# A change to a kernel

A Trainium2 kernel in raw Bass. Each change is traced through the code before it is run; then its result is given, and at the end why.

## The inputs

From the reference program:

~~~python
D_MODEL = 2048
BATCH = 1
SEQ = 256
DEPTH = 2
N_MIXERS = 2
POOL_WINDOWS = (2, 4, 8, 16)
N_POOL_GROUPS = 4
POOL_GROUP_DIM = D_MODEL // N_POOL_GROUPS
ATTN_PATTERNS = ((128, 1), (512, 4), (2048, 16))
N_ATTN_GROUPS = 3
HEAD_DIM = 128
N_SLOTS = 8
GROUP_WIDTH = N_SLOTS * HEAD_DIM
QKV_WIDTH = 3 * N_ATTN_GROUPS * GROUP_WIDTH
BLOCK = 128
N_TOTAL_HEADS = N_ATTN_GROUPS * N_SLOTS
D_FF = 4 * D_MODEL
LN_EPS = 1e-5
DEEPNORM_ALPHA = (2 * DEPTH) ** 0.25
DEEPNORM_BETA = (8 * DEPTH) ** -0.25
N_POOL_LAYERS = (DEPTH + 1) // 2
N_ATTN_LAYERS = DEPTH // 2
DEPTH_2 = 1
MIX_WIDTH = D_MODEL
SSM_WIDTH = MIX_WIDTH // 2
SSM_GROUP = 16
SSM_GROUPS = SSM_WIDTH // SSM_GROUP
SSM_STATE = 64
DT_MIN = 1e-3
DT_MAX = 1e-1
QK_NOPE_DIM = 128
QK_ROPE_DIM = 64
V_HEAD_DIM = 128
MLA_WIDTH = MIX_WIDTH - SSM_WIDTH
MLA_HEADS = MLA_WIDTH // V_HEAD_DIM
Q_LORA_RANK = D_MODEL // 4
KV_LORA_RANK = D_MODEL // 8
ROPE_THETA = 10000.0
Q_BLOCK = 128
CONV_WIDTH = 3
RMS_EPS = 1e-6
def setup_inputs(seed=0):
    out = dict(first_inputs(seed))
    for name, value in second_inputs(seed + 1).items():
        if name != "x":
            out[name + "_2"] = value
    return out
def setup_inputs(seed=0):
    import zlib
    import numpy as np
    out = dict(_drawn_inputs(seed))
    spreads = {}
    factors = {'attn_norm_w_2': 3.322,
     'ssm_lambda_re_2': 200.0,
     'ssm_lambda_im_2': 32.088,
     'ssm_log_dt_2': 35.856,
     'ssm_b_re_2': 44.576,
     'ssm_b_im_2': 45.088,
     'ssm_c_re_2': 44.448,
     'ssm_c_im_2': 44.68,
     'ssm_b_glu_2': 3.357}
    for name, (base, spread) in spreads.items():
        noise = np.random.default_rng([zlib.crc32(name.encode()), seed]).standard_normal(out[name].shape)
        drawn = base * np.exp(spread * noise) if base else spread * noise
        out[name] = __import__('jax').numpy.asarray(drawn.astype(out[name].dtype))
    for name, factor in factors.items():
        out[name] = (out[name] * factor).astype(out[name].dtype)
    return out
~~~

## The kernel

This version passes the check below. Parts that the changes do not touch are left out, as marked.

~~~python
from contextlib import ExitStack
import concourse.bass as bass
from concourse import mybir
F32 = mybir.dt.float32
F32R = mybir.dt.float32r
I32 = mybir.dt.int32
ALU = mybir.AluOpType
ACT = mybir.ActivationFunctionType
AX = mybir.AxisListType
P = 128
T = 256
D = 2048
# ... lines 13 to 16 left out
SLOTS = 4
CW = 2048
# ... lines 19 to 91 left out
W_PARTS = ((0, 0, 1), (0, 1, 2), (0, 2, 3), (0, 3, 4), (1, 0, 2), (1, 2, 4), (2, 0, 2), (2, 2, 4), (3, 0, 2), (3, 2, 4))
ENDS = [n for n, (_, _, j1) in enumerate(W_PARTS) if j1 == 4]
INNER = {n: i for i, n in enumerate(n for n in range(len(W_PARTS)) if n not in ENDS)}
# ... lines 95 to 115 left out
        self.eng, self.sem, self.n, self.it, self.per = eng, sem, 0, None, 0
# ... lines 117 to 125 left out
        self.it, self.per, self.start = it, per, self.n
    def leave(self, times):
        assert self.n - self.start == self.per, (self.n - self.start, self.per)
        self.it = None
        self.n = self.start + self.per * times
def build(nc, x_t, x_rows, gain_rows, weights, ssm_compact, ssm_skip, features, consts, dist_table, ssm_lam, positions, out):
    with ExitStack() as ctx:
        def sem(name):
            return ctx.enter_context(nc.semaphore(name))
# ... lines 135 to 162 left out
        raw = sb("raw", [P, SLOTS, CW])
        whi = sb("whi", [P, SLOTS, CW], F32R)
# ... lines 165 to 201 left out
        v_rows = at("v_rows", 56, [P, V_SLOTS, 2, HD])
        score = at("score", 64, [P, N_GROUPS, 384])
        prob_t = at("prob_t", 68.5, [P, N_GROUPS, 384])
        qk_turns = at("qk_turns", 86, [P, 2, 512])
        heads_buf = (score, prob_t)
        dist = at("dist", 73.5, [P, N_GROUPS, 384])
        b_wide = at("b_wide", 78, [P, 2, 2, STEP, 32])
        c_wide = at("c_wide", 80, [P, 2, 2, STEP + 1, 32])
        job_tmp = at("job_tmp", 82.5, [P, 2, 2, STEP + 1, 16])
        drive_out = at("drive_out", 84, [P, 2, 2, P])
        drive_turns = at("drive_turns", 36, [P, 4, STEP, 32])
        inner_out = at("inner_out", 86, [P, 2, P])
        lag_out = at("lag_out", 87, [P, 2, P])
        compact = at("compact", 88, [P, 2, 4, 16])
        b_lag = at("b_lag", 88.5, [P, 2, STEP, 32])
        c_lag = at("c_lag", 89.5, [P, 2, STEP, 32])
        state = at("state", 32, [P, 2, PAIRS, ROUND + T // STEP])
        u_step = at("u_step", 50, [P, PAIRS, T // STEP])
        mix_in = at("mix_in", 58, [P, 7, T])
        drive_tab = at("drive_tab", 65, [P, 3, 8, 2, P])
        read_tab = at("read_tab", 65, [P, 16, 3, P])
        scan_room = at("scan_room", 89, [P, 784])
        scan_tmp = scan_room[:, 0:588].rearrange("p (k n) -> p k n", k=2)
        rest_tmp = scan_room[:, 588:784].rearrange("p (k n) -> p k n", k=2)
        cq_hi = at("cq_hi", 0, [P, 4, T], F32R)
        cq_lo = at("cq_lo", 4, [P, 4, T], F32R)
        ckv_hi = at("ckv_hi", 8, [P, 2, T], F32R)
        ckv_lo = at("ckv_lo", 10, [P, 2, T], F32R)
        m_io = at("m_io", 12, [P, 2, 3, T])
        q_tmp = at("q_tmp", 12, [P, 4, T])
        kv_tmp = at("kv_tmp", 18, [P, 2, T])
        y_mix = at("y_mix", 24, [P, 8, T])
        m_prob_buf = at("m_prob_buf", 58, [P, 384])
        m_turned_buf = at("m_turned_buf", 59.5, [P, 384])
        k_rope = at("k_rope", 61, [P, 2, T])
        k_waved = at("k_waved", 64, [P, T])
        mla_out = at("mla_out", 50, [P, 8, T])
        gelu_hi = at("gelu_hi", 73, [P, 8, T], F32R)
        gelu_lo = at("gelu_lo", 81, [P, 8, T], F32R)
        gate_out = at("gate_out", 32, [P, 8, T])
        ssm_tmp = at("ssm_tmp", 40, [P, 8, T])
        ssm_hi = at("ssm_hi", 65, [P, 8, T], F32R)
        ssm_lo = at("ssm_lo", 32, [P, 8, T], F32R)
        mla_sum = at("mla_sum", 46, [P, T])
        mla_square = at("mla_square", 47, [P, T])
        v_all = [at(f"v_all{i}", k, [P, 512]) for i, k in enumerate((18, 20, 22, 63))]
        mla_std, mla_rstd = row_square, std[:, 0:2]
        mla_hi = at("mla_hi", 73, [P, 8, T], F32R)
        mla_lo = at("mla_lo", 81, [P, 8, T], F32R)
        ps = ctx.enter_context(nc.psum_tensor("ps", [P, 8, 512], F32))
        drive_dram = nc.dram_tensor("drive_tables", (PAIRS, P, 2 * P), F32, kind="Internal").ap()
        read_dram = nc.dram_tensor("read_tables", (PAIRS, P, 3 * P), F32, kind="Internal").ap()
        def half(bank, h):
            return ps[:, bank, h * T:(h + 1) * T]
        def group_ps(g):
            return block_ps((0, 1, 0, 3)[g])
        def block_ps(b):
            return ps[:, 2 * b:2 * b + 2, :].rearrange("p b (h t) -> p (b h) t", t=T)
        def wait_used(eng, q, s=SLOTS - 1):
            eng.wait_ge(chunk_used, q * SLOTS + (SLOTS + s + 1))
        def up_quad(q0, g, per):
            return q0 if isinstance(g, int) and g == 0 else g * per + (q0 - 1)
        def m_buf(slot, a, b):
            return m_io[:, slot % 2, a:b, :].rearrange("p a t -> p (a t)")
        def fcol(name, i):
            return feat[:, bass.ds(FEAT[name] + i, 1)]
        def ccol(name, a=0, n=None, rows=P):
            n = dict(CONSTS)[name] - a if n is None else n
            return const[0:rows, CONST[name] + a:CONST[name] + a + n]
        landed = [sem(f"landed{i}") for i in range(SLOTS)]
        hi_ready, lo_ready, chunk_used = sem("hi_ready"), sem("lo_ready"), sem("chunk_used")
        x_landed = [sem(f"x_landed{i}") for i in range(len(X_PARTS))]
        piece_landed = [sem(f"piece_landed{i}") for i in range(6)]
        piece_hi, piece_lo, pool_made, pool_turned, half_placed = (
            sem(n) for n in ("piece_hi", "piece_lo", "pool_made", "pool_turned", "half_placed"))
        const_landed, feat_landed, dist_landed, lam_landed, out_landed = sem("const_landed"), sem("feat_landed"), sem("dist_landed"), sem("lam_landed"), sem("out_landed")
        ones_ready = sem("ones_ready")
        x_hi_ready, x_lo_ready, resid_landed, resid_ready = sem("x_hi_ready"), sem("x_lo_ready"), sem("resid_landed"), sem("resid_ready")
        tail_done, tok_var, tok_std, tok_xc, tok_turned, tok_y, x_scaled, row_used = (
            sem(n) for n in ("tail_done", "tok_var", "tok_std", "tok_xc", "tok_turned", "tok_y", "x_scaled", "row_used"))
        rows_landed = {n: sem("rows_landed_" + n) for n in ("mix0", "mlp0", "mix1", "mlp1", "final")}
        rows_biased, rows_squared, first_rstd = sem("rows_biased"), sem("rows_squared"), sem("first_rstd")
        block_free, early_ready = sem("block_free"), sem("early_ready")
        final_gained, final_rstd, final_scaled = sem("final_gained"), sem("final_rstd"), sem("final_scaled")
        down_free = sem("down_free")
        up_made, up_turned, up_moved = sem("up_made"), sem("up_turned"), sem("up_moved")
        rows_made, rows_staged, rows_turned = sem("rows_made"), sem("rows_staged"), sem("rows_turned")
        hidden_ready, hidden_hi, hidden_lo = sem("hidden_ready"), sem("hidden_hi"), sem("hidden_lo")
        conv_start, conv_done, sig_ready = sem("conv_start"), sem("conv_done"), sem("sig_ready")
        pad_ready, summed, pooled, pooled_hi, pooled_lo = (sem(n) for n in ("pad_ready", "summed", "pooled", "pooled_hi", "pooled_lo"))
        y_hi, y_lo, powers_ready = sem("y_hi"), sem("y_lo"), sem("powers_ready")
        norm_sq, norm_var, norm_std, norm_y, norm_hi, norm_lo = (
            sem(n) for n in ("norm_sq", "norm_var", "norm_std", "norm_y", "norm_hi", "norm_lo"))
        qk_made, qk_turned, qk_moved, v_ready = (sem(n) for n in ("qk_made", "qk_turned", "qk_moved", "v_ready"))
        scores_done, shift_ready, exp_done, prob_ready = sem("scores_done"), sem("shift_ready"), sem("exp_done"), sem("prob_ready")
        prob_turned, turned, turned_copied, head_done, head_hi, head_lo = (
            sem(n) for n in ("prob_turned", "turned", "turned_copied", "head_done", "head_hi", "head_lo"))
        compact_landed, skip_landed, job_ready, job_turned, job_lags, job_copied, lags_copied, inner_ready, reads_stored, drive_stored, inner_stored = (
            sem(n) for n in ("compact_landed", "skip_landed", "job_ready", "job_turned", "job_lags", "job_copied", "lags_copied",
                             "inner_ready", "reads_stored", "drive_stored", "inner_stored"))
        drive_landed = [sem(f"drive_landed{i}") for i in range(3)]
        read_landed, fill_free = sem("read_landed"), sem("fill_free")
        angles_ready, trig_ready, table_ready = sem("angles_ready"), sem("trig_ready"), sem("table_ready")
        drive_done, state_copied, scan_done, scan_rest_done, y_done, y_ready = (
            sem(n) for n in ("drive_done", "state_copied", "scan_done", "scan_rest_done", "y_done", "y_ready"))
        x_tail_free, mla_sq, mla_var, mla_root = sem("x_tail_free"), sem("mla_sq"), sem("mla_var"), sem("mla_root")
        ssm_sq, ssm_var, ssm_root, ssm_high, ssm_low, y_other = (sem(n) for n in ("ssm_sq", "ssm_var", "ssm_root", "ssm_high", "ssm_low", "y_other"))
        gelu_ready, gelu_hi_ready, gelu_lo_ready, glu_sig, gated = (
            sem(n) for n in ("gelu_ready", "gelu_hi_ready", "gelu_lo_ready", "glu_sig", "gated"))
        v_made, v_copied = sem("v_made"), sem("v_copied")
        m_q, m_q_copied, m_kv_copied, k_wave_ready, rope_done, rope_ready, m_score, m_shift, m_exp, m_prob, m_turned, m_pt, m_out, m_out_copied = (
            sem(n) for n in ("m_q", "m_q_copied", "m_kv_copied", "k_wave_ready", "rope_done", "rope_ready", "m_score", "m_shift", "m_exp", "m_prob",
                             "m_turned", "m_pt", "m_out", "m_out_copied"))
        act_steps, dve_steps, pool_steps = sem("act_steps"), sem("dve_steps"), sem("pool_steps")
        source = {"q": [(block_free, 2 + BLOCK["proj"] + 3)], "kv": [(block_free, 2 + BLOCK["proj"] + 4)]}
        def norm_tmp(name):
            return {"q": q_tmp, "kv": kv_tmp}[name][:]
        def norm_ps(name):
            return half({"q": 0, "kv": 1}[name], 0)
        def down_ps(nb):
            return ps[:, 4 + 2 * (nb % 2):6 + 2 * (nb % 2), :]
        def fill_bank(kind, nb):
            n = FILL[kind, nb]
            return 0 if n == 5 else 2 if n >= 6 and n % 2 == 0 else 6
        def rows_of(a, nb):
            return a[:, :, 512 * nb:512 * nb + 512]
        def row_block(a, tt, nb):
            return a[:, tt, 512 * nb:512 * nb + 512]
        def load_x(eng, n):
            k0, k1 = X_PARTS[n]
            a, b = (k % 4 * T for k in (k0, k1 - 1))
            eng.dma_start(x_in[:, k0:k1, :], x_t[k0 // 4, :, a:b + T].rearrange("p (n t) -> p n t", t=T)).then_inc(x_landed[n], 16)
        def load_part(eng, n):
            s, j0, j1 = W_PARTS[n]
            c = slice(512 * j0, 512 * j1)
            eng.dma_start(raw[:, s, c], weights[s, :, c]).then_inc(landed[s] if n in ENDS else piece_landed[INNER[n]], 16)
        def place_squares(op, b, rows, rest):
            u = u_pad[:, b, :, PAD:PAD + T]
            for i in rows:
                for j in range(4):
                    part = pool_turns[32 * i:32 * i + 32].rearrange("p t (k q c) -> p q t k c", q=4, c=32)[:, j]
                    to = u[32 * j:32 * j + 32].rearrange("p k (t i c) -> p i t k c", t=2, c=32)[:, i]
                    ins = op(to, part, *rest)
            return ins
        block = ctx.enter_context(nc.Block())
        def scan_view(pairs):
# ... lines 348 to 405 left out
        def _(sp):
            def load(q, s, width=CW):
                sp.wait_ge(lo_ready, q * SLOTS + (s + 1))
                sp.dma_start(raw[:, s, 0:width],
# ... lines 410 to 491 left out
        def _(act):
            step = Steps(act, act_steps)
            def hi1(q, s, width=CW):
                act.wait_ge(landed[s], q * 16 + 16)
                act.wait_ge(chunk_used, q * SLOTS + (s + 1))
                act.activation(whi[:, s, 0:width], raw[:, s, 0:width], ACT.Copy).then_inc(hi_ready, 1)
# ... lines 498 to 597 left out
                ins.then_inc(lags_copied, 1)
                act.wait_ge(drive_stored, j * 16 + 16)
                act.wait_ge(job_turned, j + 2)
                if last:
                    ins = act.activation(drive_out[:].rearrange("p e r c -> p (e r c)"), ps[:, 2, :], ACT.Copy)
                else:
                    for i in range(4):
                        for k in range(STEP):
                            ins = act.activation(drive_out[32 * k:32 * k + 32, :, :, 32 * i:32 * i + 32].rearrange("p e r c -> p (e r) c"),
                                                 drive_turns[32 * i:32 * i + 32, :, k, :], ACT.Copy)
                ins.then_inc(job_copied, 1)
                act.wait_ge(job_copied, j + 2)
                act.dma_start(drive_dram[pairs].rearrange("e p c -> p e c"), drive_out[:].rearrange("p e r c -> p e (r c)")).then_inc(drive_stored, 16)
            def inner_store(j):
                act.wait_ge(inner_ready, j + 1)
                act.dma_start(read_dram[bass.ds(j * 2, 2), :, 2 * P:3 * P].rearrange("e p c -> p e c"), inner_out[:]).then_inc(inner_stored, 16)
            def mlp(name, tables=False):
                q0, h0 = QUAD[name], HIDDEN[name]
                n = FF // HID
                def activate(g):
                    if not (isinstance(g, int) and g == 0):
                        act.wait_ge(hidden_lo, g + h0)
                    move_up(g + UP[name], hid, up_turns, ACT.Relu)
                    act.activation(hid[:], hid[:], ACT.Square).then_inc(hidden_ready, 1)
                def split(g, last=False):
                    act.wait_ge(hidden_ready, g + (h0 + 1))
                    if not last and not (isinstance(g, int) and g == 0):
                        wait_used(act, g * 2 + q0)
                    act.activation(last_hi[:] if last else hid_hi[:], hid[:], ACT.Copy).then_inc(hidden_hi, 1)
                hi4(q0 + 1)
                activate(0)
                split(0)
                with act.Fori(0, n - 2) as g:
                    hi4(g * 2 + (q0 + 2))
                    activate(g + 1)
                    for s in range(SLOTS):
                        if tables and s == 2:
                            table_out(g)
                        hi1(g * 2 + (q0 + 3), s)
                    split(g + 1)
                    if tables:
                        inner_store(g)
                hi4(q0 + 2 * n - 2)
                activate(n - 1)
                split(n - 1, True)
                for s in range(SLOTS):
                    if tables and s == 2:
                        table_out(n - 2)
                    hi1(q0 + 2 * n - 1, s)
                if name == "mlp1":
                    act.wait_ge(landed[2], QUAD["mixer"] * 16 + 16)
                    act.activation(early_hi[:], raw[:, 2, :], ACT.Copy).then_inc(early_ready, 1)
                if tables:
                    inner_store(n - 2)
                    row_sqrt(name, 0, "ln_eps")
                    table_out(JOBS - 1, True)
                    inner_store(n - 1)
            load_x(act, 0)
            for n in (1, 3):
                load_part(act, n)
            def x_high(n):
                k0, k1 = X_PARTS[n]
                act.wait_ge(x_landed[n], 16)
                act.activation(xhi[:, k0:k1, :], x_in[:, k0:k1, :], ACT.Copy).then_inc(x_hi_ready, 1)
            def part_high(n):
                s, j0, j1 = W_PARTS[n]
                c = slice(512 * j0, 512 * j1)
                act.wait_ge(landed[s] if n in ENDS else piece_landed[INNER[n]], 16)
                act.activation(whi[:, s, c], raw[:, s, c], ACT.Copy).then_inc(hi_ready if n in ENDS else piece_hi, 1)
# ... lines 667 to 673 stand in the diff
            act.wait_ge(pad_ready, 1)
            def place_u(b):
                act.wait_ge(pool_turned, 2 * b + 2)
                place_squares(act.activation, b, range(2) if b == 3 else range(4), (ACT.Copy,)).then_inc(half_placed if b == 3 else block_free, 1)
            def pooled_high(g):
                act.wait_ge(pooled, g + 1)
                if g >= 3:
                    wait_used(act, QUAD["pool_group"], g - 3)
                act.activation(pool_hi[g % 3][:], win_a[:, :, PAD:PAD + T] if (4 - g) % 2 else win_b[:, :, PAD:PAD + T],
                               ACT.Copy).then_inc(pooled_hi, 1)
            def mixed_high(g):
                grp = 3 - g
                act.wait_ge(block_free, 2 + BLOCK["pool_group"] + g + 1)
                act.activation(xhi[:, 4 * grp:4 * grp + 4, :], u_pad[:, g, :, PAD:PAD + T], ACT.Copy).then_inc(y_hi, 1)
                hi1(QUAD["pool_out"], g)
            for s in range(3):
                hi1(1, s)
            place_u(0)
            hi1(1, 3)
            for s in range(3):
                hi1(2, s)
            pooled_high(0)
            hi1(2, 3)
            place_u(1)
            scale_resid(0)
            hi1(3, 0)
            hi1(3, 1)
            scale_resid(1)
            hi1(3, 2)
            pooled_high(1)
            hi1(3, 3)
            place_u(2)
            g0 = QUAD["pool_group"]
            hi1(g0, 0)
            hi1(g0, 1)
            hi1(g0, 2)
            pooled_high(2)
            place_u(3)
            hi1(g0, 3)
            act.wait_ge(half_placed, 1)
            act.wait_ge(block_free, 6)
            load_compact(0)
            pooled_high(3)
            mixed_high(0)
            mixed_high(1)
            mixed_high(2)
            mixed_high(3)
            act.wait_ge(lam_landed, 32)
            act.activation(par[:, 0, :], lam[:, 2, :], ACT.Exp).then_inc(trig_ready, 1)
            hi4(QUAD["pool_out"] + 1)
            act.wait_ge(angles_ready, 1)
            act.activation(par[:, 1, :], par[:, 1, :], ACT.Exp).then_inc(trig_ready, 1)
            act.wait_ge(angles_ready, 3)
            act.activation(par[:, 2, :], par[:, 2, :], ACT.Sin)
            act.activation(par[:, 3, :], par[:, 3, :], ACT.Sin).then_inc(trig_ready, 1)
            hi4(QUAD["pool_out"] + 2)
            act.wait_ge(angles_ready, 4)
            act.activation(rope_wave[:], rope_wave[:], ACT.Sin, scale=ccol("sign")).then_inc(trig_ready, 1)
            hi4(QUAD["pool_out"] + 3)
            act.wait_ge(const_landed, 16)
            act.wait_ge(feat_landed, 16)
            tail("mix0", "ln_eps", y_x, QUAD["mlp0"])
            mlp("mlp0", True)
            tail("mlp0", "ln_eps", y_x, QUAD["attn"])
            def copy_v(b):
                n, bank = 4 * VALUES[b] % V_SLOTS, 2 * (b % 2)
                wait_used(act, QUAD["attn"] + b)
                act.activation(v_rows[:, n:n + 4].rearrange("p n t d -> p t n d"), ps[:, bank:bank + 2, :].rearrange("p t (n d) -> p t n d", d=HD),
                               ACT.Copy).then_inc(v_ready, 1)
# ... lines 743 to 1105 left out
        def _(dve):
            step = Steps(dve, dve_steps)
            def lo1(q, s, width=CW):
                dve.wait_ge(hi_ready, q * SLOTS + (s + 1))
                dve.tensor_tensor(wlo[:, s, 0:width], raw[:, s, 0:width], whi[:, s, 0:width].bitcast(F32),
# ... lines 1111 to 1184 left out
            def tail(name, last, sem_, base, y, q, widths=(CW,) * 4, none=False, scale=None):
# ... lines 1186 to 1200 left out
                elif n == 2:
# ... lines 1202 to 1263 left out
                wait_used(dve, q, nb)
                add_rows(nb, 4 + 2 * (nb % 2), down_free, 2)
            def mlp(name, tables=False):
                q0, h0 = QUAD[name], HIDDEN[name]
                n = FF // HID
                def split(g, hi=hid_hi, lo=hid_lo):
                    dve.wait_ge(hidden_hi, g + (h0 + 1))
                    dve.tensor_tensor(lo[:], hid[:], hi[:].bitcast(F32), ALU.subtract).then_inc(hidden_lo, 1)
                def turn_job(j):
                    dve.wait_ge(job_ready, j + 1)
                    dve.wait_ge(job_copied, j + 1)
                    dve.transpose(drive_turns[:].rearrange("p a k c -> p (a k c)"), b_wide[:].rearrange("p e r k c -> p (e r k c)")).then_inc(job_turned, 1)
                u0 = UP[name]
                lo4_first(q0, up_turns, u0)
                rescale("mix" + name[-1])
                split(0)
                lo4_turn(q0 + 2, up_turns, u0 + 1, q0 + 1, 2, u0 + 1)
                if tables:
                    turn_job(0)
                lo4_add(q0 + 3, q0 + 2)
                split(1)
                with dve.Fori(1, n - 2) as g:
                    lo4_turn(g * 2 + (q0 + 2), up_turns, g + (u0 + 1), g * 2 + (q0 + 1), 0, g + (u0 + 1))
                    if tables:
                        turn_job(g)
                    lo4_add(g * 2 + (q0 + 3), g * 2 + (q0 + 2))
                    split(g + 1)
                q = q0 + 2 * n - 2
                lo4_turn(q, up_turns, u0 + n - 1, q - 1, 0, u0 + n - 1)
                add_down(q, 0)
                split(n - 1, last_hi, last_lo)
                lo1(q + 1, 0)
                for s in range(1, SLOTS):
                    if tables and s == 1:
                        turn_job(n - 2)
                    add_down(q, s)
                    lo1(q + 1, s)
            dve.sem_inc(lo_ready, SLOTS)
            dve.memset(ones[:], 1.0).then_inc(ones_ready, 1)
            dve.memset(win_a[:, :, 0:PAD], 0.0)
            dve.memset(win_b[:, :, 0:PAD], 0.0)
            dve.memset(u_pad[:, :, :, 0:PAD].rearrange("p a n t -> p (a n) t"), 0.0).then_inc(pad_ready, 1)
            def op(out_, a, b_, o):
                step(dve.tensor_tensor(out_, a, b_, o))
                step.settle()
            def reduce_angle(out_, angle, tmp, turns, quarter, right):
                def ts(o, a, s1, s2, o1, o2=ALU.bypass):
                    step(dve.tensor_scalar(o, a, s1, s2, o1, o2) if s2 is not None else dve.tensor_scalar(o, a, s1, None, o1))
                    step.settle()
                two_pi = TWO_PI
                c1 = 6.28125
                c2 = 0.0019350051879882812
                c3 = two_pi - c1 - c2
                magic = 12582912.0
                ts(tmp, angle, turns, quarter, ALU.mult, ALU.add)
                ts(tmp, tmp, magic, None, ALU.add)
                ts(tmp, tmp, magic, None, ALU.subtract)
                for n, c in enumerate((c1, c2, c3)):
                    step(dve.scalar_tensor_tensor(out=out_, in0=tmp, scalar=-c, in1=angle if n == 0 else out_, op0=ALU.mult, op1=ALU.add))
                    step.settle()
                ts(out_, out_, right, None, ALU.add)
                ts(out_, out_, 3.1415925, -3.1415925, ALU.min, ALU.max)
            def x_low_first(n):
                k0, k1 = X_PARTS[n]
                dve.wait_ge(x_hi_ready, n + 1)
                dve.tensor_tensor(xlo[:, k0:k1, :], x_in[:, k0:k1, :], xhi[:, k0:k1, :].bitcast(F32), ALU.subtract).then_inc(x_lo_ready, 1)
            def part_low(n):
                s, j0, j1 = W_PARTS[n]
                c = slice(512 * j0, 512 * j1)
                if n in ENDS:
                    dve.wait_ge(hi_ready, s + 1)
                else:
                    dve.wait_ge(piece_hi, INNER[n] + 1)
                dve.tensor_tensor(wlo[:, s, c], raw[:, s, c], whi[:, s, c].bitcast(F32),
                                  ALU.subtract).then_inc(lo_ready if n in ENDS else piece_lo, 1)
            def turn_u(b):
                if b:
                    dve.wait_ge(block_free, 2 + b)
                for tt in range(2):
                    if tt == 0:
                        dve.wait_ge(pool_made, b + 1)
                    else:
                        wait_used(dve, b)
                    dve.transpose(pool_turns[:, tt, :], ps[:, 2 * (b % 2) + tt, :]).then_inc(pool_turned, 1)
# ... lines 1348 to 1353 stand in the diff
                part_low(n)
            lr, li, dt = lam[:, 0, :], lam[:, 1, :], par[:, 0, :]
            lo1(1, 0)
            lo1(1, 1)
            turn_u(0)
            lo1(1, 2)
            lo1(1, 3)
            lo1(2, 0)
            a_re, na_im, z_re, nz_im, z_im = c_pow[:, 0, 1, :], c_pow[:, 2, 1, :], *(z_pow[:, i, STEP - 1, :] for i in range(3))
            n_re, den, a_im = (par[:, i, :] for i in (4, 5, 6))
            tmp = par[:, 0, :]
            def first_angles():
                dve.wait_ge(trig_ready, 1)
                op(par[:, 1, :], lr, dt, ALU.mult)
                dve.sem_inc(angles_ready, 1)
                op(par[:, 4, :], li, dt, ALU.mult)
                reduce_angle(par[:, 2, :], par[:, 4, :], par[:, 5, :], 1.0 / TWO_PI, 0.0, 0.0)
                dve.sem_inc(angles_ready, 1)
                reduce_angle(par[:, 3, :], par[:, 4, :], par[:, 5, :], 1.0 / TWO_PI, 0.25, TWO_PI / 4)
                dve.sem_inc(angles_ready, 1)
            def parameters():
                dve.wait_ge(trig_ready, 3)
                op(a_re, par[:, 1, :], par[:, 3, :], ALU.mult)
                op(a_im, par[:, 1, :], par[:, 2, :], ALU.mult)
                step(dve.tensor_scalar(n_re, a_re, 1.0, None, ALU.subtract))
                step.settle()
                op(den, lr, lr, ALU.mult)
                op(tmp, li, li, ALU.mult)
                op(den, den, tmp, ALU.add)
                op(z_re, n_re, lr, ALU.mult)
                op(tmp, a_im, li, ALU.mult)
                op(z_re, z_re, tmp, ALU.add)
                op(z_im, a_im, lr, ALU.mult)
                op(tmp, n_re, li, ALU.mult)
                op(z_im, z_im, tmp, ALU.subtract)
                step(dve.reciprocal(den, den))
                step.settle()
                op(z_re, z_re, den, ALU.mult)
                op(z_im, z_im, den, ALU.mult)
                step(dve.tensor_scalar(nz_im, z_im, -1.0, None, ALU.mult))
                step(dve.tensor_scalar(na_im, a_im, -1.0, None, ALU.mult))
                step.settle()
            rope_tmp, rope_angle = std[:], rstd[:]
            def rope_angles():
                step(dve.tensor_copy(rope_angle, pos_i))
                step.settle()
                dve.wait_ge(const_landed, 16)
                dve.wait_ge(lam_landed, 32)
                step(dve.tensor_scalar(rope_angle, rope_angle, ccol("freq"), None, ALU.mult))
                step.settle()
            def step_power(k):
                times(dve, step, tmp, c_pow[:, 0, k, :], c_pow[:, 2, k, :], c_pow[:, 0, k - 1, :], c_pow[:, 2, k - 1, :], a_re, a_im, na_im)
            def factor_power(k):
                times(dve, step, tmp, z_pow[:, 0, k, :], z_pow[:, 1, k, :], z_pow[:, 0, k + 1, :], z_pow[:, 1, k + 1, :], a_re, a_im, na_im)
            def pooled_mean(g):
                dve.wait_ge(summed, g + 1)
                res = (win_a if (4 - g) % 2 else win_b)[:, :, PAD:PAD + T]
                dve.scalar_tensor_tensor(out=res, in0=res, scalar=1.0 / POOL_WINDOWS[3 - g], in1=u_pad[:, g, :, PAD:PAD + T],
                                         op0=ALU.mult, op1=ALU.subtract).then_inc(pooled, 1)
            def pooled_low(g):
                dve.wait_ge(pooled_hi, g + 1)
                res = win_a if (4 - g) % 2 else win_b
                dve.tensor_tensor(pool_lo[g % 3][:], res[:, :, PAD:PAD + T], pool_hi[g % 3][:].bitcast(F32),
                                  ALU.subtract).then_inc(pooled_lo, 1)
            def mixed_out(g):
                grp = 3 - g
                wait_used(dve, QUAD["pool_group"], g)
                for nt in range(4):
                    ins = dve.tensor_scalar(u_pad[:, g, nt, PAD:PAD + T], group_ps(g)[:, nt, :],
                                            fcol("pool_scale", 4 * grp + nt), None, ALU.mult)
# ... lines 1424 to 1467 left out
            for nb in range(3):
# ... lines 1469 to 1473 left out
                elif nb == 1:
# ... lines 1475 to 1659 left out
            dve.tensor_tensor(wlo[:, 2, :], raw[:, 2, :], early_hi[:].bitcast(F32), ALU.subtract).then_inc(lo_ready, 1)
# ... lines 1661 to 1913 left out
            for nb in range(4):
# ... lines 1915 to 1920 left out
                elif nb == 2:
# ... lines 1922 to 2057 left out
        def _(pe):
# ... lines 2059 to 2068 left out
            def tile(o, s, off, stride, kts, xh, xl, x_ready=None):
                for k in range(kts):
# ... lines 2071 to 2073 left out
                    ins = three(o, whi[:, s, c], wlo[:, s, c], xh[:, k, :], xl[:, k, :], k == 0, k == kts - 1)
                return ins
            def rows_first(name, q, width, between):
                def place(tt):
                    return ps[:, ROWED_IN[name] + tt, 0:width], slice(tt * P, tt * P + P)
                def high(tt, p):
# ... lines 2080 to 2082 left out
                    for j in range(4):
                        pe.matmul(o, xhi[:, 4 * p + j, t], whi[:, p, j * width:j * width + width], start=p + j == 0, stop=False)
                def low_x(tt, p):
                    o, t = place(tt)
                    pe.wait_ge(norm_lo, LO0[name] + 4 * tt + p + 1)
                    for j in range(4):
                        ins = pe.matmul(o, xlo[:, 4 * p + j, t], whi[:, p, j * width:j * width + width], start=False, stop=tt == 1 and p + j == 6)
# ... lines 2090 to 2112 left out
            def rows_mixed(name, q, width, between):
                def place(tt):
                    return ps[:, ROWED_IN[name] + tt, 0:width], slice(tt * P, tt * P + P)
                def weight(p):
                    return early_hi if p == 2 else whi[:, p]
# ... lines 2118 to 2151 left out
            def quad_tile(q, set_, s, slot, n_used, x_ready=None, order=range(DT), free=False):
                chunk(q, slot)
                o = block_ps(set_)[:, s, :]
                for n, k in enumerate(order):
# ... lines 2156 to 2158 left out
                    ins = three(o, whi[:, s, c], wlo[:, s, c], xhi[:, k, :], xlo[:, k, :], n == 0, n == DT - 1)
# ... lines 2160 to 2171 left out
            def rows_tile(o, s, tt, kts, xh, xl, first, last, j0=0):
                t = slice(tt * P, tt * P + P)
                for j, k in enumerate(kts, j0):
                    c = slice(j * 512, j * 512 + 512)
                    pe.matmul(o, xh[:, k, t], whi[:, s, c], start=first and j == 0, stop=False)
                    pe.matmul(o, xh[:, k, t], wlo[:, s, c], start=False, stop=False)
                    ins = pe.matmul(o, xl[:, k, t], whi[:, s, c], start=False, stop=last and j == 3)
# ... lines 2179 to 2195 left out
                    ins.then_inc(tok_turned, 1)
            def down(q, u, hidden, between=None):
                pe.wait_ge(hidden_lo, hidden)
                for s in range(SLOTS):
                    if s == 2 and between is not None:
                        between()
                    chunk(q, s)
                    pe.wait_ge(down_free, u + (2 * s - 2))
                    for tt in range(2):
                        ins = rows_tile(down_ps(s)[:, tt, :], s, tt, range(4), hid_hi, hid_lo, True, True)
                    ins.then_inc(chunk_used, 1)
            def down_last(q, u, hidden, hi, lo, tables=False, between=None):
                pe.wait_ge(hidden_lo, hidden)
                for tt in range(2):
                    if tt and tables:
                        last_table()
                        table_lags(JOBS - 1)
                    for s in range(SLOTS):
                        if tt == 0:
                            chunk(q, s)
                            if s % 2 == 0:
                                pe.wait_ge(down_free, u - 2 + s)
                        else:
                            pe.wait_ge(down_free, u + s + 1)
                        rows_tile(ps[:, 4 + s, :], s, tt, range(4), hi, lo, True, True).then_inc(chunk_used if tt else tail_done, 1)
                        if tt and s == 1 and between is not None:
                            between()
            def last_table():
                pe.wait_ge(job_ready, JOBS)
                for e in range(2):
                    for r in range(2):
                        ins = pe.transpose(ps[:, 2, (2 * e + r) * P:(2 * e + r + 1) * P], b_wide[:, e, r].rearrange("p k c -> p (k c)"), ccol("ident"))
                ins.then_inc(job_turned, 1)
            def table_lags(j):
                pe.wait_ge(job_ready, j + 1)
                pe.wait_ge(lags_copied, j + 1)
                for e in range(2):
                    ins = pe.matmul(ps[:, 3, e * P:e * P + P], b_lag[:, e].rearrange("p k c -> p (k c)"),
                                    c_lag[:, e].rearrange("p k c -> p (k c)"), start=True, stop=True)
                ins.then_inc(job_lags, 1)
            def mlp(name, other, tables=False):
                q0, h0, n, u0 = QUAD[name], HIDDEN[name], FF // HID, UP[name]
                def rest(g):
                    def job():
                        pe.wait_ge(up_turned, 2 * u0 + 4)
                        table_lags(g)
                    down(g * 2 + (q0 + 2), g * 8 + UNITS[name], g + (h0 + 1), job if tables else None)
                first = "mix" + name[-1]
                def turn_other():
                    pe.wait_ge(down_free, other)
                    turn_x(first, resid, 1)
                def turn_next():
                    pe.wait_ge(job_copied, JOBS + 1)
                    pe.wait_ge(lags_copied, JOBS + 1)
                    turn_x("mlp0", resid, 0)
                rows_first(first, q0, 512, turn_other)
                up_rows(q0 + 1, 2)
                if tables:
                    pe.wait_ge(const_landed, 16)
                with pe.Fori(0, n - 2) as g:
                    rest(g)
                    up_rows(g * 2 + (q0 + 3), 0, g * 2 + (2 * u0 + 4))
                rest(n - 2)
                down_last(q0 + 2 * n - 1, UNITS[name] + 8 * (n - 1), h0 + n, last_hi, last_lo, tables, turn_next if tables else None)
            pe.wait_ge(ones_ready, 1)
            for _ in range(WARM):
                pe.matmul(half(7, 0)[:, 0:P], ones[:], ones[:], start=True, stop=True)
            for n, (s, j0, j1) in enumerate(W_PARTS):
                pieces = [(tt, j) for tt in range(2) for j in range(j0, j1)]
                if n in WITH_X:
                    pe.wait_ge(x_hi_ready, WITH_X[n] + 1)
                if n in ENDS:
                    pe.wait_ge(hi_ready, s + 1)
                else:
                    pe.wait_ge(piece_hi, INNER[n] + 1)
                for tt, j in pieces:
                    pe.matmul(ps[:, tt, :], xhi[:, 4 * s + j, tt * P:tt * P + P], whi[:, s, 512 * j:512 * j + 512], start=s + j == 0, stop=False)
                if n in WITH_X:
                    pe.wait_ge(x_lo_ready, WITH_X[n] + 1)
                for tt, j in pieces:
                    pe.matmul(ps[:, tt, :], xlo[:, 4 * s + j, tt * P:tt * P + P], whi[:, s, 512 * j:512 * j + 512], start=False, stop=False)
                if n in ENDS:
                    chunk(0, s)
                else:
                    pe.wait_ge(piece_lo, INNER[n] + 1)
                for tt, j in pieces:
                    ins = pe.matmul(ps[:, tt, :], xhi[:, 4 * s + j, tt * P:tt * P + P], wlo[:, s, 512 * j:512 * j + 512], start=False, stop=s + j == 6)
                    if tt == 0 and s + j == 6:
                        ins.then_inc(pool_made, 1)
                if n in ENDS:
                    ins.then_inc(chunk_used, 1)
            for b in range(1, 4):
                if b >= 2:
                    pe.wait_ge(pool_turned, 2 * b - 2)
                for s in range(SLOTS):
                    chunk(b, s)
                    for tt in range(2):
                        ins = rows_tile(ps[:, 2 * (b % 2) + tt, :], s, tt, range(4 * s, 4 * s + 4), xhi, xlo, s == 0, s == 3)
                        if tt == 0 and s == 3:
                            ins.then_inc(pool_made, 1)
                    ins.then_inc(chunk_used, 1)
            for g in range(4):
                b = BLOCK["pool_group"] + g
                pe.wait_ge(pooled_lo, g + 1)
                if g < 2:
                    pe.wait_ge(pool_turned, 2 * g + 6)
                elif g == 2:
                    pe.wait_ge(block_free, b + 1)
                chunk(QUAD["pool_group"], g)
                for nt in range(4):
                    ins = tile(group_ps(g)[:, nt, :], g, nt * P, 512, 4, pool_hi[g % 3], pool_lo[g % 3])
                ins.then_inc(chunk_used, 1)
            q, u = QUAD["pool_out"], UNITS["pool_out"]
            def pool_rows(n, tt, s):
                return rows_tile(down_ps(n)[:, tt, :], s, tt, range(12 - 4 * s, 16 - 4 * s), xhi, xlo, s == 0, s == 3)
            for nb in range(3):
                pe.wait_ge(down_free, u + 2 * nb - 2)
                for s in range(SLOTS):
                    chunk(q + nb, s)
                    if nb == 0:
                        pe.wait_ge(y_lo, s + 1)
                    pool_rows(nb, 0, s)
                    pool_rows(nb, 1, s).then_inc(chunk_used, 1)
            pe.wait_ge(down_free, u + 4)
            for s in range(SLOTS):
                chunk(q + 3, s)
                ins = pool_rows(3, 0, s)
            ins.then_inc(tail_done, 1)
            pe.wait_ge(block_free, 2 + BLOCK["proj"])
            pe.wait_ge(const_landed, 16)
            for s in range(SLOTS):
                pool_rows(3, 1, s).then_inc(chunk_used, 1)
                if s == 1:
                    turn_x("mix0", resid, 0)
            mlp("mlp0", u + 8, True)
            def turn_attn():
                pe.wait_ge(down_free, UNITS["mlp0"] + 128)
                turn_x("mlp0", resid, 1)
            def attn_slots(b, s0, s1):
                q, bank = QUAD["attn"] + b, 2 * (b % 2)
                if s0 == 0 and b >= 2:
                    if b - 2 in VALUES:
                        pe.wait_ge(v_ready, VALUES[b - 2] + 1)
                    else:
                        pe.wait_ge(qk_turned, 2 * PAIRED[b - 2] + 2)
                for s in range(s0, s1):
                    chunk(q, s)
# ... lines 2343 to 2433 left out
            for tt in range(2):
                for s in range(SLOTS):
# ... lines 2436 to 2444 left out
                    elif s % 2:
# ... lines 2446 to 2525 left out
            def project_v():
# ... lines 2527 to 2529 left out
                for i in range(4):
# ... lines 2531 to 2534 left out
                    for k in range(2):
                        c = slice(1024 * k + 512 * nb, 1024 * k + 512 * nb + 512)
                        pe.matmul(o, ckv_hi[:, k, t], whi[:, s, c], start=k == 0, stop=False)
                        pe.matmul(o, ckv_hi[:, k, t], wlo[:, s, c], start=False, stop=False)
                        ins = pe.matmul(o, ckv_lo[:, k, t], whi[:, s, c], start=False, stop=k == 1)
# ... lines 2540 to 2585 left out
            def out_ready(kind, i):
# ... lines 2587 to 2592 left out
                elif n == 4:
                    pe.wait_ge(glu_sig, 4)
                elif i % 2 == 0 and n != 6:
# ... lines 2596 to 2598 left out
                elif i < 2:
# ... lines 2600 to 2658 left out
            for tt in range(2):
                for i in range(4, 8):
# ... lines 2661 to 2667 left out
                    elif i % 2:
# ... lines 2669 to 2808 left out
~~~

## The check

Each version is built for the chip and then run in the instruction-level simulator with its race detector on. The run must end, and the outputs must be finite and agree with the reference within bounds. A version can fail by a data race, a semaphore race, a deadlock, NaN or inf, wrong values, a read of memory that it has not written, or a refusal by the build. The simulator fills memory that was never written with NaN and refuses most reads of bytes that still belong to an earlier tile.

## Change 1, to the kernel above

~~~diff
--- before.py
+++ after.py
@@ -667,7 +667,8 @@
             for n in range(len(W_PARTS)):
                 if n in WITH_X:
                     x_high(WITH_X[n])
-                part_high(n)
+                if n:
+                    part_high(n)
             def scale_resid(tt):
                 act.wait_ge(resid_landed, 16)
                 act.mul(resid[:, tt, :], resid[:, tt, :], ALPHA).then_inc(resid_ready, 1)
@@ -1348,6 +1349,8 @@
                 if b == 3:
                     dve.wait_ge(pool_turned, 8)
                     place_squares(dve.tensor_copy, b, range(2, 4), ()).then_inc(block_free, 1)
+            dve.wait_ge(piece_landed[INNER[0]], 16)
+            dve.tensor_copy(whi[:, 0, 0:512], raw[:, 0, 0:512]).then_inc(piece_hi, 1)
             for n in range(len(W_PARTS)):
                 if n in WITH_X:
                     x_low_first(WITH_X[n])
~~~

### Trace

1. The hunks.
 - Hunk 1, scalar queue: the loop over `W_PARTS` calls `part_high(n)` only for n from 1 to 9. The scalar write of `whi[:, 0, 0:512]`, its wait on `piece_landed[INNER[0]]` and its increment of `piece_hi` are gone.
 - Hunk 2, vector queue: before the `x_low_first`/`part_low` loop come a wait on `piece_landed[INNER[0]]` for 16 and a `tensor_copy` of `raw[:, 0, 0:512]` into `whi[:, 0, 0:512]`, which increments `piece_hi` by 1.

2. Numbering. `W_PARTS` has ten entries. `ENDS` holds those with j1 == 4: n = 3, 5, 7, 9. `INNER` therefore maps 0→0, 1→1, 2→2, 4→3, 6→4, 8→5. Part 0 is (0, 0, 1), so c = 0:512 in slot 0. The new copy names the same columns, and `INNER[0]` is 0. Shapes agree at [128, 512].

3. Is the operand legal? `whi` is F32R and `raw` is allocated by `sb` with no dtype given, beside other F32 buffers. The vector queue already writes high/low results such as `xlo` and `wlo` through `tensor_tensor`, and both operands of the copy are in SBUF with 4-byte elements. The Trainium skill's overview page lists copy and cast as ordinary operations of this engine. No refusal follows from the printed lines.

4. Is the source present? `load_part` increments `piece_landed[INNER[n]]` by 16 for part 0, and the new wait asks for 16, the full count. The read of `raw` is ordered. Which queue issues part 0 is in left-out lines; the printed scalar lines issue parts 1 and 3.

5. Can the vector queue block itself? Before the copy stand only `sem_inc`, memsets and definitions, then one DMA wait. Nothing in that wait depends on the scalar or tensor queue. `piece_hi` still receives six increments in total: one from the vector queue, five from the scalar queue (n = 1, 2, 4, 6, 8). So the later thresholds, up to 6, are all reached, and no hang appears.

6. Who increments `piece_hi`, and in which order? Before the change all six came from one queue in program order, so value k+1 meant that inner parts 0..k were complete. Now the first scalar increment is for n = 1, after `act.wait_ge(landed[s] if n in ENDS else piece_landed[INNER[n]], 16)` with `INNER[1]` = 1, and after any `x_high`. The vector increment follows `piece_landed[0]`. Does any line make the scalar part 1 follow the vector copy? `part_high(1)` waits on its own DMA only; `x_high` waits on `x_landed[n]` only. The two DMAs here, with separate semaphores, give no order between them, and the engines have independent instruction streams. Nothing orders the two increments.

7. First trip on the tensor queue, n = 0: `pe.wait_ge(piece_hi, INNER[n] + 1)` is a wait for 1. The value 1 can come from the vector copy, or from the scalar activation of part 1. In the second case the matmuls read `whi[:, 0, 512 * j:...]` with j = 0 while the vector copy may not have been made. So this wait can be met by different increments.

8. Same trip on the vector queue: `part_low(0)` waits `piece_hi` ≥ 1, then reads `whi[:, 0, 0:512]`, just written by the same engine. The Trainium skill's VectorE page says that program order alone does not make such a read after write safe. The value 1 may again be the scalar's, so this wait does not establish its producer either.

9. Next trips. For n = 1 the tensor queue waits for 2. With the scalar running ahead, parts 1 and 2 alone can give 2 without part 0, and for n = 2 the wait for 3 needs three increments, of which the vector copy may be missing if an end part is also passed (n = 3 does not count here, n = 4 gives the third). The last, n = 8, waits for 6 and needs every increment, so only that one is unambiguous.

10. Other semaphores: `hi_ready`, `piece_lo`, `lo_ready` and `chunk_used` keep their producers and counts, because part 0 never fed `hi_ready`.

11. Ranking. The deciding fault is the shared `piece_hi`, incremented by two unordered engines while early waits ask for low counts. It holds on every schedule as a lack of order, whereas stale or unwritten `whi` being read needs an unlucky arrival of the two DMAs. The resulting unordered access to `whi[:, 0, 0:512]` is a consequence of the same ambiguity. The forecast is a semaphore race, with a data race the next likely report.

Verdict before the run: it fails with a semaphore race (chance of passing: 4 in 100).

### Result

The version failed with a semaphore race.

~~~text
SemaphoreRace: Activation (I-610) increments semaphore 118:piece_hi from 1 to 2 and is not ordered after DVE (I-3191)'s wait for it >= 1, which can be met by DVE (I-3187) (incremented it to 1) and also by this update: on hardware the wait may pass after either.
~~~

## Trying a fix

Steps 6 to 8 found it: I-3187 is the vector copy's increment to 1, I-610 the scalar increment for part 1, I-3191 `part_low(0)`'s wait. The scalar increments must follow the copy's; one scalar wait before part 1 serves the vector and tensor waits alike.

~~~diff
--- before.py
+++ after.py
@@ -670,4 +670,6 @@
                 if n:
                     part_high(n)
+                else:
+                    act.wait_ge(piece_hi, 1)
             def scale_resid(tt):
                 act.wait_ge(resid_landed, 16)
~~~

Only the vector copy can bring `piece_hi` to 1, so the scalar increments for parts 1, 2, 4, 6 and 8 follow it and give 2 to 6 in order. The copy waits for part 0's DMA alone, so no cycle appears. No count or space changes. The remaining risk is a fault hidden so far, such as the rounding of the vector copy into F32R; it seems small. Chance of passing: 90 in 100.

The patched version passed the check.

The run confirms that one scalar wait closes the semaphore race and that nothing else the check tests for lay behind it; the patched version was not run on a chip. The patch cures the fault with more order than needed: the scalar queue may not begin part 1 until the vector copy is done, so the overlap of those two writes is given up. The change itself stands. The printed code shows no other place to mend.

## Why change 1 failed

Where each increment adds the same amount, and leaving aside the increments that the waiting engine already knows to be in the count, a count stands for particular work only if it needs every increment, if the increments that can make it up are ordered, or if every increment left out of the count comes after the wait or after the increments counted. Before the change the scalar queue alone raised `piece_hi`, in part order, so a count named its parts.

A chip could be harmed too (not run). The tensor queue's wait for 1 could pass on the scalar's part, letting matmuls read `whi[:, 0, 0:512]` before the copy.

The trace in hindsight. The forecast was right. Step 6 decided it. Step 8 found the wait that the message names, on the vector queue; step 7's tensor-queue wait has the same fault but is not in the message. Step 9 is false: before the tensor queue reaches n = 1 it has passed `pe.wait_ge(piece_lo, INNER[n] + 1)` for part 0, which `part_low(0)` meets after the copy on the same in-order queue. The vector increment is therefore already in the count at the tensor queue's waits for 2 and more, and there only the wait for 1 is ambiguous. Step 4 left open which queue issues part 0's DMA. The cause does not rest on it, but the fix's claim that no cycle appears does: that DMA must not be issued behind the new scalar wait. The lines that issue it are left out, and the passing run is the evidence for that. The data race that step 11 ranked second was not reported for the patched version, in which both readers' waits for 1 can be met by the vector copy alone.

To carry over. When one of several producers of a counting semaphore moves to another engine, list every wait on that semaphore and ask whether some increment that the wait does not count is ordered neither after the wait nor after those increments that it counts and that the waiting engine does not already know to be in the count.
